# A change to a kernel

A Trainium2 kernel in Tile for eight cores. Each change is traced through the code before it is run; then its result is given, and at the end why.

## The inputs

From the reference program:

~~~python
D_MODEL = 1024
BATCH = 1
SEQ = 1024
DEPTH = 1
HEAD_DIM = 64
ROPE_THETA = 10000.0
NORM_EPS = 1e-6
NEG_INF = -1e30
BIG = 1e4
NSA_HEADS = 8
NSA_KV_HEADS = 2
NSA_GROUP = NSA_HEADS // NSA_KV_HEADS
CMP_BLOCK = 32
CMP_STRIDE = 16
CMP_HIDDEN = 256
SLC_BLOCK = 64
SLC_TOPN = 8
SLC_LOCAL = 2
WINDOW = 512
NSA_QCHUNK = 64
DSA_HEADS = 8
IDX_HEADS = 4
IDX_DIM = 64
DSA_TOPK_MAX = 256
DSA_QCHUNK = 128
D_FF = -(-8 * D_MODEL // (3 * 256)) * 256
IN_SPLIT = (
    NSA_HEADS * HEAD_DIM,
    NSA_KV_HEADS * HEAD_DIM,
    NSA_KV_HEADS * HEAD_DIM,
    NSA_KV_HEADS * HEAD_DIM,
    NSA_KV_HEADS * HEAD_DIM,
    NSA_KV_HEADS * HEAD_DIM,
    NSA_KV_HEADS * HEAD_DIM,
    3 * NSA_HEADS,
    DSA_HEADS * HEAD_DIM,
    HEAD_DIM,
    HEAD_DIM,
    IDX_HEADS * IDX_DIM,
    IDX_DIM,
    IDX_HEADS,
    2 * D_MODEL,
)
D_IN = sum(IN_SPLIT)
kernel_name = 'hybrid_nsa_dsa_gated_block'
_drawn_inputs = setup_float32
def setup_float32(seed: int = 0) -> dict:
    key = jax.random.key(0)
    ks = jax.random.split(key, 17)
    f32 = jnp.float32
    def w(k, shape, fan_in):
        return jax.random.normal(k, shape, f32) * fan_in ** -0.5
    def gain(k, shape):
        return 1.0 + 0.05 * jax.random.normal(k, shape, f32)
    return {
        'x': jax.random.normal(ks[0], (BATCH, SEQ, D_MODEL), f32),
        'norm_mix': gain(ks[1], (DEPTH, D_MODEL)),
        'w_in': w(ks[2], (DEPTH, D_MODEL, D_IN), D_MODEL),
        'cmp_pos_k': 0.1 * jax.random.normal(ks[3], (DEPTH, CMP_BLOCK, HEAD_DIM), f32),
        'cmp_w1_k': w(ks[4], (DEPTH, CMP_BLOCK * HEAD_DIM, CMP_HIDDEN), CMP_BLOCK * HEAD_DIM),
        'cmp_w2_k': w(ks[5], (DEPTH, CMP_HIDDEN, HEAD_DIM), CMP_HIDDEN),
        'cmp_pos_v': 0.1 * jax.random.normal(ks[6], (DEPTH, CMP_BLOCK, HEAD_DIM), f32),
        'cmp_w1_v': w(ks[7], (DEPTH, CMP_BLOCK * HEAD_DIM, CMP_HIDDEN), CMP_BLOCK * HEAD_DIM),
        'cmp_w2_v': w(ks[8], (DEPTH, CMP_HIDDEN, HEAD_DIM), CMP_HIDDEN),
        'w_branch_nsa': w(ks[9], (DEPTH, NSA_HEADS * HEAD_DIM, D_MODEL), NSA_HEADS * HEAD_DIM),
        'w_branch_dsa': w(ks[10], (DEPTH, DSA_HEADS * HEAD_DIM, D_MODEL), DSA_HEADS * HEAD_DIM),
        'w_out': w(ks[11], (DEPTH, D_MODEL, D_MODEL), D_MODEL),
        'norm_ffn': gain(ks[12], (DEPTH, D_MODEL)),
        'w_gate': w(ks[13], (DEPTH, D_MODEL, D_FF), D_MODEL),
        'w_up': w(ks[14], (DEPTH, D_MODEL, D_FF), D_MODEL),
        'w_down': w(ks[15], (DEPTH, D_FF, D_MODEL), D_FF),
        'norm_final': gain(ks[16], (D_MODEL,)),
    }
def setup_float32(seed=0):
    import zlib
    import numpy as np
    out = dict(_drawn_inputs(seed))
    spreads = {}
    factors = {'norm_mix': 3.323, 'cmp_pos_k': 8.0, 'cmp_pos_v': 3.856, 'norm_ffn': 3.703}
    for name, (base, spread) in spreads.items():
        noise = np.random.default_rng([zlib.crc32(name.encode()), seed]).standard_normal(out[name].shape)
        drawn = base * np.exp(spread * noise) if base else spread * noise
        out[name] = __import__('jax').numpy.asarray(drawn.astype(out[name].dtype))
    for name, factor in factors.items():
        out[name] = (out[name] * factor).astype(out[name].dtype)
    return out
def setup_inputs():
    return {k: jnp.asarray(v).astype(jnp.bfloat16) for k, v in setup_float32(0).items()}
~~~

## The kernel

This version passes the check below. Parts that the changes do not touch are left out, as marked.

~~~python
import ml_dtypes
import numpy as np
from concourse import bass, mybir
from concourse.libnrt import PhysicalAddress, get_dma_mask_from_physical
from concourse.replica_groups import logical_to_physical_core_id
F32 = mybir.dt.float32
F16 = mybir.dt.float16
BF = mybir.dt.bfloat16
U16 = mybir.dt.uint16
I32 = mybir.dt.int32
AF = mybir.ActivationFunctionType
OP = mybir.AluOpType
AX = mybir.AxisListType
# ... lines 14 to 18 left out
def _tables():
# ... lines 20 to 35 left out
    add = np.where(~adm, -1e30, np.where(forced, 1e4, 0.0)).astype(np.float32)
# ... lines 37 to 56 left out
    ident = np.eye(128, dtype=np.float16)
# ... lines 58 to 66 left out
def kernel(tc, ins, outs):
# ... lines 68 to 81 left out
    PS_ = tc.tile_pool(name="ps", bufs=1, space=bass.MemoryType.PSUM)
    AT = tc.tile_pool(name="att", bufs=1, side="right")
    with P_ as sb, W_ as wp, PS_ as ps:
        at = AT.__enter__()
# ... lines 86 to 101 left out
        def big(name="big"):
            return ps.tile([128, 1024], F32, name=name, tag="big", bufs=2)
        def bank(name="st"):
            return ps.tile([128, 512], F32, name=name, tag="st", bufs=3)
        def trb(shape, dt=F16, name="tr"):
            return ps.tile(shape, dt, name=name, tag="st", bufs=3)
        def bc(ap, axis, shape):
            return ap.unsqueeze(axis).to_broadcast(shape)
# ... lines 110 to 123 left out
        qall = at.tile([128, 6, 512], F16, name="qall")
        qtail = at.tile([128, 2, 256], F16, name="qtail")
        ident = c16[:, 0:128]
        E4 = c16[:, 128:640]
# ... lines 128 to 133 left out
        hm = small[:, 193:197]
# ... lines 135 to 156 left out
        wbr = [wload(ins[n][0].rearrange("(k p) c -> p k c", p=128), (4, 1024)) for n in ("w_branch_nsa", "w_branch_dsa")]
        wo_v = ins["w_out"][0].rearrange("(k p) c -> p k c", p=128)
        wo = [wload(wo_v[:, 4 * a:4 * a + 4, :], (4, 1024)) for a in range(2)]
        w2 = tp.tile([128, 2, 2, 64], BF, name="w2")
# ... lines 161 to 177 left out
        def mm(out, terms, first=True, last=True):
            n = len(terms)
            for i, (l, r_) in enumerate(terms):
                pe.matmul(out, lhsT=l, rhs=r_, start=(first and i == 0), stop=(last and i == n - 1), skip_group_check=True)
        def rope(dst, z, cs, nh, eng=None, after=None):
            dve = eng or nc.vector
            t2 = tp.tile([128, 8, 64], F32, name="ropet", tag="xT1k" if eng else "ropet", bufs=1)
            c = bc(cs[:, 0:32], 1, [128, nh, 32])
            s_ = bc(cs[:, 32:64], 1, [128, nh, 32])
# ... lines 187 to 211 left out
        def n_T(src, a, tag, copy):
            pt = ps.tile([128, 8, 128], F16, name="xT", tag="st", bufs=3)
# ... lines 214 to 252 left out
        act.copy(out=sendi[:], in_=ptk[:])
# ... lines 254 to 270 left out
        for part, dst in ((0, iqT), (1, iqL)):
# ... lines 272 to 278 left out
        act.copy(out=kcp[:, 4:6, :], in_=z0[:, 2:4, :])
# ... lines 280 to 290 left out
        act.copy(out=send1[:], in_=ptc[:].rearrange("p c d -> p (c d)"))
# ... lines 292 to 294 left out
        act.copy(out=kz[:, 0:2, :], in_=z2[:, 0:2, :])
        act.copy(out=kz[:, 2:4, :], in_=z2[:, 4:6, :])
        act.copy(out=kz[:, 4:5, :], in_=z2[:, 8:9, :])
# ... lines 298 to 303 left out
        def index_mm(h):
# ... lines 305 to 307 left out
            rl = tp.tile([128, 1024], F32, name="rl", tag="rl", bufs=2)
            act.activation(out=rl[:], in_=pi[:], func=AF.Relu)
            if h == 0:
                dve.tensor_scalar(out=score[:], in0=rl[:], scalar1=iw[:, 0:1], scalar2=None, op0=OP.mult)
            else:
                dve.scalar_tensor_tensor(out=score[:], in0=rl[:], scalar=iw[:, h:h + 1], in1=score[:], op0=OP.mult, op1=OP.add)
        index_mm(0)
        act.copy(out=send3[:, 0:2, 0:64], in_=z2[:, 2:4, :])
        act.copy(out=send3[:, 2:4, 0:64], in_=z2[:, 6:8, :])
        act.copy(out=send3[:, 4:5, 0:64], in_=z2[:, 9:10, :])
        index_mm(1)
        index_mm(2)
        pkt = trb([64, 5, 128], name="pkt")
        for c in range(5):
            pe.transpose(out=pkt[:, c, :], in_=k16[:, c, :], identity=ident)
        act.copy(out=send2[:], in_=pkt[:])
# ... lines 324 to 331 left out
        V = r3[:].rearrange("p r (c d) -> p r c d", c=5)
        ROUNDS = 12
        ra = at.tile([128, 1], F32, name="ra")
        sn = at.tile([128, 1024], F32, name="sn")
        s16 = at.tile([128, 1024], F16, name="s16")
        nb0 = at.tile([128, 1], F32, name="nb0")
        pool.memset(nb0[:], 0.0)
        pre0 = at.tile([128, 1], F32, name="pre0")
        pool.memset(pre0[:], -0.5)
        cnt0 = at.tile([128, 1], F32, name="cnt0")
        rs_ = {"u": nb0, "pre": pre0, "k": 0}
        def normalise_scores():
            dve.tensor_reduce(out=ra[:], in_=score[:], axis=AX.X, op=OP.max, apply_absolute_value=True)
            dve.tensor_scalar(out=ra[:], in0=ra[:], scalar1=1e-30, scalar2=None, op0=OP.max)
            dve.reciprocal(out=ra[:], in_=ra[:])
            dve.scalar_tensor_tensor(out=sn[:], in0=score[:], scalar=ra[:, 0:1], in1=cneg, op0=OP.mult, op1=OP.add)
        def rnd():
            k = rs_["k"]
            assert k < ROUNDS
            rs_["k"] = k + 1
            sj = at.tile([128, 1024], F16, name="sj", tag="sj")
            cnt = at.tile([128, 1], F32, name="cnt", tag="cnt", bufs=2) if k else cnt0
            act.activation(out=sj[:], in_=(s16 if k else sn)[:], func=AF.Sign, scale=2.0 ** max(k - 1, 0), bias=rs_["u"][:, 0:1], accum_out=cnt[:])
            u = at.tile([128, 1], F32, name="u", tag="u", bufs=2)
            pool.tensor_scalar(out=u[:], in0=cnt[:], scalar1=float(2 * TOPK - S), scalar2=rs_["pre"][:, 0:1], op0=OP.is_lt, op1=OP.add)
            pre = at.tile([128, 1], F32, name="pre", tag="pre", bufs=2)
            pool.tensor_scalar(out=pre[:], in0=u[:], scalar1=2.0, scalar2=-0.5, op0=OP.mult, op1=OP.add)
            rs_["u"], rs_["pre"] = u, pre
        zq_ = tp.tile([128, 1024], F16, name="zeq", tag="a1")
        zr = tp.tile([128, 1024], F16, name="zrank", tag="a2")
        n0 = at.tile([128, 1], F32, name="n0")
        def zeros_0():
            dve.tensor_scalar(out=zq_[:], in0=sn[:], scalar1=0.0, scalar2=None, op0=OP.is_equal)
        def zeros_a():
            dve.tensor_tensor_scan(out=zr[:], data0=zq_[:], data1=zq_[:], initial=1024.0, op0=OP.add, op1=OP.max)
        def zeros_w():
            dve.tensor_scalar(out=n0[:], in0=zr[:, 1023:1024], scalar1=cnt0[:, 0:1], scalar2=2.0, op0=OP.subtract, op1=OP.mult)
            dve.tensor_scalar(out=n0[:], in0=n0[:], scalar1=1024.0, scalar2=None, op0=OP.add)
            dve.scalar_tensor_tensor(out=zq_[:], in0=zr[:], scalar=-4.0, in1=zq_[:], op0=OP.mult, op1=OP.mult)
        def zeros_b():
            dve.scalar_tensor_tensor(out=sn[:], in0=zq_[:], scalar=n0[:, 0:1], in1=sn[:], op0=OP.add, op1=OP.min)
        KO = [0, 256, 768, 1536, 2560]
        KD = at.tile([128, 2560], F16, name="KD")
# ... lines 375 to 378 left out
        def topk():
            hi_ = at.tile([128, 1], F32, name="hi_")
            dve.tensor_scalar(out=hi_[:], in0=rs_["u"][:], scalar1=-2.0 ** (1 - ROUNDS), scalar2=2.0 ** -ROUNDS, op0=OP.mult, op1=OP.add)
            zk_ = at.tile([128, 1024], F16, name="zk_")
            need = at.tile([128, 1], F32, name="need")
            dve.tensor_scalar(out=zk_[:], in0=s16[:], scalar1=hi_[:, 0:1], scalar2=0.0, op0=OP.is_gt, op1=OP.add, accum_out=need[:])
            dve.scalar_tensor_tensor(out=score[:], in0=zk_[:], scalar=-8.0, in1=sn[:], op0=OP.mult, op1=OP.add)
            t8 = at.tile([128, 8], F32, name="t8")
            dve.max(out=t8[:], in_=score[:])
            yield
            dve.tensor_scalar(out=need[:], in0=need[:], scalar1=-1.0, scalar2=float(TOPK), op0=OP.mult, op1=OP.add)
            dve.tensor_scalar(out=need[:], in0=need[:], scalar1=8.0, scalar2=None, op0=OP.min)
            o8 = at.tile([128, 8], F32, name="o8")
            th = at.tile([128, 1], F32, name="th")
            dve.scalar_tensor_tensor(out=o8[:], in0=iota8, scalar=need[:, 0:1], in1=t8[:], op0=OP.is_equal, op1=OP.mult, accum_out=th[:])
            dve.tensor_scalar(out=th[:], in0=th[:], scalar1=-2.0, scalar2=None, op0=OP.max)
            for j in range(4):
                a, b = 32 * j, 32 * j + 32
                dve.tensor_scalar(out=KD[96:128, KO[j]:KO[j + 1]], in0=sn[a:b, 0:256 * (j + 1)], scalar1=th[a:b, 0:1], scalar2=None, op0=OP.is_lt)
# ... lines 398 to 401 left out
        def q_mm(name, terms):
            zqs[name] = bank("zq" + name)
            mm(zqs[name][:], terms)
        def q_rope(name):
            rqs[name] = tp.tile([128, 8, 64], F32, name="rq", tag="rq", bufs=2)
            rope(rqs[name][:], zqs[name][:].rearrange("p (h d) -> p h d", d=64), csq, 8)
            q16s[name] = tp.tile([128, 8, 64], F16, name="q16", tag="q16", bufs=2)
            dve.tensor_copy(out=q16s[name][:], in_=rqs[name][:])
        def q_rope_pool(name):
            zs = tp.tile([128, 8, 64], F32, name="zs", tag="xT0k")
            act.copy(out=zs[:].rearrange("p h d -> p (h d)"), in_=zqs[name][:])
            rqs[name] = tp.tile([128, 8, 64], F32, name="rq", tag="rq", bufs=2)
            rope(rqs[name][:], zs[:], csq, 8, eng=pool)
            q16s[name] = tp.tile([128, 8, 64], F16, name="q16", tag="q16", bufs=2)
            pool.tensor_copy(out=q16s[name][:], in_=rqs[name][:])
        def q_turn(src):
            pt = trb([64, 8, 128], name="pt")
            for h in range(8):
                pe.transpose(out=pt[:, h, :], in_=src[:, h, :], identity=ident)
            return pt
        def q_out(pt, c, g):
            act.copy(out=qall[0:64, c + g, :].rearrange("p (j h i) -> p h j i", j=4, h=4),
                     in_=pt[:, 4 * g:4 * g + 4, :].rearrange("p h (j i) -> p h j i", j=4))
        th_a = tp.tile([128, 24], F32, name="th_a")
        ga = tp.tile([128, 24], F16, name="ga")
        ga32 = tp.tile([128, 24], F32, name="ga32")
# ... lines 428 to 433 stand in the diff
        def gate_a():
# ... lines 435 to 444 stand in the diff
        def gm(c, half):
            if half == 0:
                pgms[c] = bank("pgm")
            mm(pgms[c][:], [(qh[:, k, :], wG[c][:, k, :]) for k in range(4 * half, 4 * half + 4)], first=half == 0, last=half == 1)
        def gm_out(c):
            act.activation(out=sg[:, 512 * c:512 * c + 512], in_=pgms[c][:], func=AF.Tanh, scale=0.5)
        phs, pbs, bias = {}, {}, {}
        gel = tp.tile([128, 4, 128], F32, name="gel", tag="a3")
        g16 = tp.tile([128, 4, 128], F16, name="g16")
        glo = tp.tile([128, 2, 128], F16, name="glo")
        def c_bias(a):
            pb = ps.tile([128, 4], F32, name="pb", tag="o", bufs=1)
            for hc in range(2):
                mm(pb[:, hc:hc + 1], [(w1[a][:, l, 128 * hc:128 * hc + 128], post[:, a, l:l + 1]) for l in range(16)])
# ... lines 459 to 462 left out
        def c_mm(a, hc):
            if hc == 0:
                phs[a] = bank("ph")
            terms = [(l, c0) for l in range(16) for c0 in ((0, 2) if a == 0 else (4,))]
            for i, (l, c0) in enumerate(terms):
                o = phs[a][:, 256 * hc:256 * hc + 256].rearrange("p (g n) -> p g n", g=2)[:, :, (1 if l < 8 else 0):(65 if l < 8 else 64)]
                mv = r1[:].rearrange("p r (c m e) -> p c r m e", c=6, e=8)[:, c0:c0 + 2, :, :, l % 8]
                pe.matmul(o.rearrange("p g (r m) -> p g r m", r=8), lhsT=w1[a][:, l, 128 * hc:128 * hc + 128], rhs=mv,
                          start=(i == 0), stop=(i == len(terms) - 1), skip_group_check=True)
        def c_gelu(a):
            for hc in range(2):
                act.activation(out=gel[:, 2 * a + hc, 0:126].rearrange("p (g n) -> p g n", g=2),
                               in_=phs[a][:, 256 * hc:256 * hc + 256].rearrange("p (g n) -> p g n", g=2)[:, :, 1:64],
                               func=AF.Gelu_apprx_tanh, bias=bias[a][:, hc:hc + 1])
        def c_round(a):
            dve.tensor_copy(out=g16[:, 2 * a:2 * a + 2, 0:126], in_=gel[:, 2 * a:2 * a + 2, 0:126])
            if a == 0:
                dve.tensor_tensor(out=glo[:, :, 0:126], in0=gel[:, 0:2, 0:126], in1=g16[:, 0:2, 0:126], op=OP.subtract)
        kch = tp.tile([64, 2, 64], F16, name="kch")
        kcl = tp.tile([64, 2, 64], F16, name="kcl")
        pool.memset(kch[:], 0.0)
        pool.memset(kcl[:], 0.0)
        vcs = tp.tile([64, 2, 64], F16, name="vcs")
        def c_keys():
            pkc = trb([64, 512], F32, name="pkc")
            mm(pkc[:, 0:126], [(w2[:, 0, hc, :], s_[:, hc, 0:126]) for hc in range(2) for s_ in (g16, glo)])
            pk_ = pkc[:, 0:126].rearrange("p (g n) -> p g n", g=2)
# ... lines 490 to 499 stand in the diff
        zc = tp.tile([128, 8], F32, name="zc")
        pc16 = tp.tile([128, 8, 64], F16, name="pc16")
        pcs = tp.tile([128, 2, 64], F32, name="pcs")
        bs = tp.tile([128, 2, 16], F32, name="bs")
        selb = tp.tile([128, 2, 16], F32, name="selb")
        m8 = tp.tile([128, 2, 8], F32, name="m8")
        sadd = tp.tile([128, 2, 64], F16, name="sadd")
        pool.memset(sadd[:], 0.0)
        acc = at.tile([128, 2, 4, 64], F32, name="acc")
        pT = tp.tile([64, 2, 512], F16, name="pT", tag="xhik")
        pos = []
        def cmp_scores():
            psc = bank("psc")
            for h in range(8):
                g = h // 4
                mm(psc[:, 64 * h:64 * h + 64], [(qFh[:, h, :], kch[:, g, :]), (qFl[:, h, :], kch[:, g, :]), (qFh[:, h, :], kcl[:, g, :])])
            dve.tensor_tensor(out=sc[:], in0=psc[:].rearrange("p (h n) -> p h n", h=8), in1=bc(cmask, 1, [128, 8, 64]), op=OP.add)
            dve.tensor_reduce(out=mxc[:], in_=sc[:], axis=AX.X, op=OP.max)
            dve.tensor_tensor(out=sc[:], in0=sc[:], in1=bc(mxc[:], 2, [128, 8, 64]), op=OP.subtract)
        def cmp_exp():
            act.activation(out=ec[:], in_=sc[:], func=AF.Exp, scale=0.125)
        def cmp_probs():
            dve.tensor_reduce(out=zc[:], in_=ec[:], axis=AX.X, op=OP.add)
            dve.reciprocal(out=zc[:], in_=zc[:])
            dve.tensor_scalar(out=zc[:], in0=zc[:], scalar1=anyv, scalar2=None, op0=OP.mult)
            dve.tensor_tensor(out=ec[:], in0=ec[:], in1=bc(zc[:], 2, [128, 8, 64]), op=OP.mult)
            for g in range(2):
                dve.tensor_reduce(out=pcs[:, g, :], in_=ec[:, 4 * g:4 * g + 4, :].rearrange("p h n -> p n h"), axis=AX.X, op=OP.add)
            dve.tensor_reduce(out=bs[:], in_=pcs[:].rearrange("p g (j f) -> p g j f", f=4), axis=AX.X, op=OP.add)
            dve.tensor_tensor(out=bs[:, :, 1:16], in0=bs[:, :, 1:16], in1=pcs[:, :, 3:60:4], op=OP.add)
            dve.tensor_tensor(out=bs[:], in0=bs[:], in1=bc(keep, 1, [128, 2, 16]), op=OP.mult)
            dve.tensor_tensor(out=bs[:], in0=bs[:], in1=bc(addc, 1, [128, 2, 16]), op=OP.add)
            for g in range(2):
# ... lines 533 to 562 stand in the diff
        nblk = [0]
        def keys(kind, kc, j, k0, k1, K):
            if kind == "dsa":
                return KD[0:K, KO[j] + k0:KO[j] + k1]
            return kT[0:K, kc, k0 // 128:k1 // 128, :]
        def pieces(kind, qi, j, k0, k1):
            c = slice(128 * j, 128 * j + 128)
            if kind == "dsa":
                return [(k0, k1, qall[:, qi, c], 128)]
            res = []
            lo = 256 * (j - 2) + 256 if kind == "win" else 0
            if kind == "win" and j >= 2 and k0 < lo:
                res.append((k0, min(k1, lo), qtail[:, qi, 128 * (j - 2):128 * (j - 2) + 128], 128))
            a, b = max(k0, lo, 0), min(k1, 256 * j)
            if a < b:
                res.append((a, b, qall[0:96, qi, c], 96))
            a, b = max(k0, 256 * j), k1
# ... lines 580 to 676 stand in the diff
        rnd()
        act.copy(out=s16[:], in_=sn[:])
        q_mm("a", [(qh[:, k, :], wQa[:, k, :]) for k in range(8)] + [(ql[:, k, :], wQa[:, k, :]) for k in range(8)])
        gate_0()
        c_bias(0)
        rnd()
        q_rope("a")
        dve.tensor_copy(out=ga32[:], in_=zgs[0][:])
        c_bias_out(0)
# ... lines 686 to 690 left out
        rnd()
        pt = q_turn(q16s["a"])
        dve.tensor_copy(out=qFh[:], in_=pt[:])
        for g in range(2):
            dve.tensor_copy(out=qall[0:64, g, :].rearrange("p (j h i) -> p h j i", j=4, h=4),
                            in_=qFh[:, 4 * g:4 * g + 4, :].rearrange("p h (j i) -> p h j i", j=4))
        dve.tensor_copy(out=qtail[0:64, :, :], in_=qall[0:64, 0:2, 256:512])
        pt = q_turn(qlo)
        dve.tensor_copy(out=qFl[:], in_=pt[:])
        rnd()
# ... lines 701 to 706 left out
        c_mm(1, 0)
        c_mm(1, 1)
        c_keys()
        rnd()
        rnd()
        c_gelu(1)
        cmp_scores()
        zeros_b()
        rnd()
# ... lines 716 to 766 stand in the diff
        LP = tc.tile_pool(name="late", bufs=1, reuse_waits="tile")
        tp = LP.__enter__()
        oa = tp.tile([128, 2, 4, 64], F16, name="oa")
        ob = tp.tile([128, 2, 4, 64], F16, name="ob")
        m1 = tp.tile([128, 1024], F16, name="m1")
        wg_v = ins["w_gate"][0].rearrange("(k p) c -> p k c", p=128)
        wu_v = ins["w_up"][0].rearrange("(k p) c -> p k c", p=128)
        wd_v = ins["w_down"][0].rearrange("(k p) c -> p k c", p=128)
        gffn = tp.tile([128, 1024], BF, name="gffn")
        pool.dma_start(out=gffn[:], in_=ins["norm_ffn"][0:1, :].to_broadcast([128, 1024]))
        gfin = tp.tile([128, 1024], BF, name="gfin")
        pool.dma_start(out=gfin[:], in_=ins["norm_final"][:].unsqueeze(0).to_broadcast([128, 1024]))
        ffw = []
        for c in range(6):
            n = 512 if c < 5 else 256
            ffw += [(v[:, :, 512 * c:512 * c + n], (8, n)) for v in (wg_v, wu_v)]
        for a in range(6):
            nk = 4 if a < 5 else 2
            ffw.append((wd_v[:, 4 * a:4 * a + nk, :], (nk, 1024)))
# ... lines 786 to 831 stand in the diff
                mm(pys[c][:], [(obT[:, k + e, :], wbr[1][:, k + e, 512 * c:512 * c + 512]) for e in range(2)], first=k == 0, last=k == 2)
        for c in range(2):
            cs_ = slice(512 * c, 512 * c + 512)
            dve.scalar_tensor_tensor(out=m2[:, cs_], in0=sg[:, 1024 + 512 * c:1536 + 512 * c], scalar=1.0, in1=pys[c][:], op0=OP.add, op1=OP.mult)
            dve.tensor_tensor(out=m2[:, cs_], in0=m2[:, cs_], in1=m1[:, cs_], op=OP.add)
        AT.__exit__(None, None, None)
        L2 = tc.tile_pool(name="late2", bufs=1, side="right", reuse_waits="tile")
        l2 = L2.__enter__()
        hres = l2.tile([128, 1024], F32, name="hres")
# ... lines 841 to 843 left out
        pool.tensor_copy(out=identb[:], in_=ident)
# ... lines 845 to 847 left out
        def turned(src, dst, c, idn, dt):
            pt = trb([128, 4, 128], dt=dt, name="ptT")
            for k in range(4):
                pe.transpose(out=pt[:, k, :], in_=src[:, 512 * c + 128 * k:512 * c + 128 * k + 128], identity=idn)
            (dve.tensor_copy if c else act.copy)(out=dst[:, 4 * c:4 * c + 4, :], in_=pt[:])
        for c in range(2):
            turned(m2, mgT, c, ident, F16)
        ph2 = [bank("pho%d" % c) for c in range(2)]
        for a, c in ((0, 0), (0, 1), (1, 0), (1, 1)):
            mm(ph2[c][:], [(mgT[:, k, :], wo[a][:, k % 4, 512 * c:512 * c + 512]) for k in range(4 * a, 4 * a + 4)], first=a == 0, last=a == 1)
        for c in range(2):
            cs_ = slice(512 * c, 512 * c + 512)
            dve.scalar_tensor_tensor(out=hres[:, cs_], in0=ph2[c][:], scalar=0.5, in1=xq[:, cs_], op0=OP.mult, op1=OP.add)
            dve.tensor_tensor(out=hg[:, cs_], in0=hres[:, cs_], in1=gffn[:, cs_], op=OP.mult)
            turned(hg, hT, c, identb[:], BF)
            act.activation(out=junk2[:, cs_], in_=hres[:, cs_], func=AF.Square, accum_out=ss2[:, c:c + 1])
        dve.tensor_tensor(out=ssh[:], in0=ss2[:, 0:1], in1=ss2[:, 1:2], op=OP.add)
# ... lines 865 to 875 left out
        for c in range(6):
            n = 512 if c < 5 else 256
            wg, wu = ffw[2 * c], ffw[2 * c + 1]
            pf = big("pf")
            mm(pf[:, 0:n], [(hT[:, k, :], wg[:, k, :]) for k in range(8)])
            mm(pf[:, 512:512 + n], [(hT[:, k, :], wu[:, k, :]) for k in range(8)])
            sl = tp.tile([128, 512], F32, name="sl", tag="sl", bufs=2)
            act.activation(out=sl[:, 0:n], in_=pf[:, 0:n], func=AF.Silu, scale=rh)
            dve.scalar_tensor_tensor(out=ffa[:, 512 * c:512 * c + n], in0=pf[:, 512:512 + n], scalar=rh, in1=sl[:, 0:n], op0=OP.mult, op1=OP.mult)
            pt = trb([128, 4, 128], name="paT")
            for k in range(n // 128):
                pe.transpose(out=pt[:, k, :], in_=ffa[:, 512 * c + 128 * k:512 * c + 128 * k + 128], identity=ident)
            dve.tensor_copy(out=aT[:, 4 * c:4 * c + n // 128, :], in_=pt[:, 0:n // 128, :])
# ... lines 889 to 892 left out
        for c, (lo, hi) in enumerate(((0, 512), (512, 800), (800, 1024))):
            cs_ = slice(lo, hi)
            pd = bank("pd%d" % c)[:, 0:hi - lo]
            mm(pd, [(aT[:, k, :], ffw[12 + k // 4][:, k % 4, cs_]) for k in range(22)])
            dve.tensor_tensor(out=hres[:, cs_], in0=pd, in1=hres[:, cs_], op=OP.add)
            act.activation(out=junk2[:, cs_], in_=hres[:, cs_], func=AF.Square, accum_out=ss3[:, c:c + 1])
        ssf = tp.tile([128, 1], F32, name="ssf")
        dve.tensor_reduce(out=ssf[:], in_=ss3[:], axis=AX.X, op=OP.add)
        rf = rsqrt_(ssf[:], "o", False)
        for c, (lo, hi) in enumerate(OC):
            dve.scalar_tensor_tensor(out=snds[c], in0=hres[:, lo:hi], scalar=rf, in1=gfin[:, lo:hi], op0=OP.mult, op1=OP.mult)
# ... lines 904 to 929 left out
~~~

## The check

Each version is built for the chip and then run in the instruction-level simulator with its race detector on. The run must end, and the outputs must be finite and agree with the reference within bounds. A version can fail by a data race, a semaphore race, a deadlock, NaN or inf, wrong values, a read of memory that it has not written, or a refusal by the build. The simulator fills memory that was never written with NaN and refuses most reads of bytes that still belong to an earlier tile. Tile gives a tile its slot at its first write; tiles of one tag take their slots in the order in which the code first writes them, while other ready work may be reordered; a deadlock over slots is found when the kernel is built.

## Change 1, to the kernel above

~~~diff
--- before.py
+++ after.py
@@ -428,6 +428,7 @@
         gtmp = tp.tile([128, 24, 4], F32, name="gtmp")
         gsel = at.tile([128, 4, 3, 2], F32, name="gsel")
         zgs = []
+        hold = {}
         def gate_0():
             zgs.append(trb([128, 24], F32, name="zga"))
             mm(zgs[0][:], [(qh[:, k, :], wK1[:, k, 256:280]) for k in range(8)])
@@ -435,10 +436,11 @@
             act.activation(out=th_a[:], in_=ga32[:], func=AF.Tanh, scale=0.5)
             dve.tensor_scalar(out=ga[:], in0=th_a[:], scalar1=0.5, scalar2=0.5, op0=OP.mult, op1=OP.add)
         def gate_b():
-            pg = trb([128, 4, 24], F32, name="pg")
+            hold["pg"] = trb([128, 4, 24], F32, name="pg")
             for j in range(4):
-                pe.matmul(pg[:, j, :], lhsT=E4[:, 128 * j:128 * j + 128], rhs=ga[:], start=True, stop=True, skip_group_check=True)
-            dve.tensor_tensor(out=gtmp[:], in0=pg[:].rearrange("p j (a h) -> p (j a) h", h=4), in1=bc(hm, 1, [128, 24, 4]), op=OP.mult)
+                pe.matmul(hold["pg"][:, j, :], lhsT=E4[:, 128 * j:128 * j + 128], rhs=ga[:], start=True, stop=True, skip_group_check=True)
+        def gate_out():
+            dve.tensor_tensor(out=gtmp[:], in0=hold["pg"][:].rearrange("p j (a h) -> p (j a) h", h=4), in1=bc(hm, 1, [128, 24, 4]), op=OP.mult)
             dve.tensor_reduce(out=gsel[:].rearrange("p j b g -> p (j b g)"), in_=gtmp[:], axis=AX.X, op=OP.add)
         sg = sb.tile([128, 2048], F16, name="sg")
         pgms = {}
@@ -490,10 +492,11 @@
             dve.tensor_copy(out=kch[:, :, 0:63], in_=pk_)
             dve.tensor_tensor(out=kcl[:, :, 0:63], in0=pk_, in1=kch[:, :, 0:63], op=OP.subtract)
         def c_values():
-            pvc = trb([64, 128], F32, name="pvc")
+            hold["pvc"] = trb([64, 128], F32, name="pvc")
             for g in range(2):
-                mm(pvc[0:63, 64 * g:64 + 64 * g], [(g16[:, 2 + hc, 63 * g:63 * g + 63], w2[:, 1, hc, :]) for hc in range(2)])
-            act.copy(out=vcs[0:63, :, :], in_=pvc[0:63, :].rearrange("p (g d) -> p g d", g=2))
+                mm(hold["pvc"][0:63, 64 * g:64 + 64 * g], [(g16[:, 2 + hc, 63 * g:63 * g + 63], w2[:, 1, hc, :]) for hc in range(2)])
+        def c_values_out():
+            act.copy(out=vcs[0:63, :, :], in_=hold["pvc"][0:63, :].rearrange("p (g d) -> p g d", g=2))
         sc = tp.tile([128, 8, 64], F32, name="sc", tag="xT0k")
         mxc = tp.tile([128, 8], F32, name="mxc")
         ec = tp.tile([128, 8, 64], F32, name="ec", tag="xT1k")
@@ -533,30 +536,34 @@
                 dve.max(out=m8[:, g, :], in_=bs[:, g, :])
                 dve.match_replace(out=selb[:, g, :], in_to_replace=m8[:, g, :], in_values=bs[:, g, :], imm_value=-3e38)
             dve.tensor_scalar(out=sadd[:, :, 1:17], in0=selb[:], scalar1=-2e38, scalar2=NEG, op0=OP.is_ge, op1=OP.mult)
-        def slc_rows():
-            for g in range(2):
-                pse = bank("pse")
-                pe.matmul(pse[64:128, :], lhsT=sadd[:, g, :], rhs=E4, start=True, stop=True, skip_group_check=True)
-                act.copy(out=qall[64:96, 2 + g, :], in_=pse[64:96, :])
+        def slc_mm(g):
+            hold["pse%d" % g] = bank("pse")
+            pe.matmul(hold["pse%d" % g][64:128, :], lhsT=sadd[:, g, :], rhs=E4, start=True, stop=True, skip_group_check=True)
+        def slc_out(g):
+            act.copy(out=qall[64:96, 2 + g, :], in_=hold["pse%d" % g][64:96, :])
         def cmp_round():
             pool.tensor_copy(out=pc16[:], in_=ec[:])
         def cmp_turn():
-            ppt = trb([64, 8, 128], name="ppt")
+            hold["ppt"] = trb([64, 8, 128], name="ppt")
             for h in range(8):
-                pe.transpose(out=ppt[:, h, :], in_=pc16[:, h, :], identity=ident)
+                pe.transpose(out=hold["ppt"][:, h, :], in_=pc16[:, h, :], identity=ident)
+        def cmp_turn_out():
             for g in range(2):
                 act.copy(out=pT[:, g, :].rearrange("p (j h i) -> p h j i", j=4, h=4),
-                         in_=ppt[:, 4 * g:4 * g + 4, :].rearrange("p h (j i) -> p h j i", j=4))
-        def cmp_out():
-            po = bank("po")
+                         in_=hold["ppt"][:, 4 * g:4 * g + 4, :].rearrange("p h (j i) -> p h j i", j=4))
+        def cmp_pv():
+            hold["po"] = po = bank("po")
             for g in range(2):
                 for j in range(4):
                     pe.matmul(po[:, 64 * (4 * g + j):64 * (4 * g + j) + 64], lhsT=pT[0:63, g, 128 * j:128 * j + 128], rhs=vcs[0:63, g, :], start=True, stop=True, skip_group_check=True)
+        def cmp_out():
             for g in range(2):
-                t = at.tile([128, 4, 64], F32, name="ct", tag="ft", bufs=2)
-                dve.tensor_tensor(out=t[:], in0=po[:, 256 * g:256 * g + 256].rearrange("p (j d) -> p j d", j=4),
+                hold["ct%d" % g] = t = at.tile([128, 4, 64], F16, name="ct", tag="ct", bufs=2)
+                dve.tensor_tensor(out=t[:], in0=hold["po"][:, 256 * g:256 * g + 256].rearrange("p (j d) -> p j d", j=4),
                                   in1=bc(gsel[:, :, 0, g], 2, [128, 4, 64]), op=OP.mult)
-                pool.tensor_tensor(out=acc[:, g, :, :], in0=acc[:, g, :, :], in1=t[:], op=OP.add)
+        def cmp_add():
+            for g in range(2):
+                pool.tensor_tensor(out=acc[:, g, :, :], in0=acc[:, g, :, :], in1=hold["ct%d" % g][:], op=OP.add)
         zst = [at.tile([128, 4, 65], F16, name="zst%d" % a) for a in range(6)]
         for a in range(6):
             pool.memset(zst[a][:], 0.0)
@@ -580,97 +587,97 @@
             if a < b:
                 res.append((a, b, qall[:, qi, c], 128))
             return res
-        def s_phase(B):
-            kind, qi, kc, _ = B
-            st = zst[nblk[0]]
-            nblk[0] += 1
+        def s_mm(b, j):
+            kind, qi, kc, _ = BL[b]
+            lo_k = max(0, 256 * (j - 2)) if kind == "win" else 0
+            n = 256 * (j + 1) - lo_k
+            t = hold["s", b, j] = (bank if j < 2 else big)("s%d" % j)
+            for a in range(0, n, 512):
+                for k0, k1, q, K in pieces(kind, qi, j, lo_k + a, lo_k + min(n, a + 512)):
+                    pe.matmul(t[:, k0 - lo_k:k1 - lo_k], lhsT=q, rhs=keys(kind, kc, j, k0, k1, K), start=True, stop=True, skip_group_check=True)
+        def s_max(b, j):
+            n = 256 * (j + 1) - (max(0, 256 * (j - 2)) if BL[b][0] == "win" else 0)
+            dve.tensor_reduce(out=zst[b][:, j, 64:65], in_=hold["s", b, j][:, 0:n], axis=AX.X, op=OP.max, negate=True)
+        def r_mm(b):
+            pr = hold["r", b] = trb([65, 512], F32, name="pr")
             for j in range(4):
-                lo_k = max(0, 256 * (j - 2)) if kind == "win" else 0
-                n = 256 * (j + 1) - lo_k
-                t, off = (bank if j < 2 else big)("s%d" % j), 0
-                for a in range(0, n, 512):
-                    for k0, k1, q, K in pieces(kind, qi, j, lo_k + a, lo_k + min(n, a + 512)):
-                        pe.matmul(t[:, off + k0 - lo_k:off + k1 - lo_k], lhsT=q, rhs=keys(kind, kc, j, k0, k1, K),
-                                  start=True, stop=True, skip_group_check=True)
-                dve.tensor_reduce(out=st[:, j, 64:65], in_=t[:, off:off + n], axis=AX.X, op=OP.max, negate=True)
-            return st
-        def r_phase(B, st):
-            kind, qi, kc, _ = B
-            pr = trb([65, 512], F32, name="pr")
-            for j in range(4):
-                pe.matmul(pr[:, 128 * j:128 * j + 128], lhsT=st[:, j, :], rhs=ident, start=True, stop=True, skip_group_check=True)
-            act.copy(out=qall[64:65, qi, :], in_=pr[64:65, :])
+                pe.matmul(pr[:, 128 * j:128 * j + 128], lhsT=zst[b][:, j, :], rhs=ident, start=True, stop=True, skip_group_check=True)
+        def r_out(b):
+            kind, qi, _, _ = BL[b]
+            act.copy(out=qall[64:65, qi, :], in_=hold["r", b][64:65, :])
             if kind == "win":
-                act.copy(out=qtail[64:65, qi, :], in_=pr[64:65, 256:512])
-        def t_phase(B):
-            kind, qi, kc, fin = B
-            o_ = ps.tile([128, 4, 65], F32, name="o", tag="o", bufs=1)
-            def pv(p, j1, pt):
-                for e in range(2):
-                    for j in range(p, j1):
-                        pe.matmul(o_[:, j, :], lhsT=pt[:, e, 128 * (j - p):128 * (j - p) + 128], rhs=V[:, 2 * p + e, kc, :],
-                                  start=(p == 0 and e == 0 and j == 0), stop=(p == 3 and e == 1), skip_group_check=True)
-            late = None
-            for p in range(4):
-                j1 = min(4, p + 3) if kind == "win" else 4
-                w = 128 * (j1 - p)
-                s_ = (big if p < 2 else bank)("sT")[:].rearrange("p (e c) -> p e c", e=2)
-                for e in range(2):
-                    kt = 2 * p + e
-                    run = []
-                    for j in range(p, j1):
-                        for k0, k1, q, K in pieces(kind, qi, j, 128 * kt, 128 * kt + 128):
-                            run.append((j, q, K))
-                    i = 0
-                    while i < len(run):
-                        j, q, K = run[i]
-                        m = i + 1
-                        if K == 96:
-                            while m < len(run) and run[m][2] == 96:
-                                m += 1
-                            q = qall[0:96, qi, 128 * j:128 * (j + m - i)]
-                        pe.matmul(s_[:, e, 128 * (j - p):128 * (j - p + m - i)], lhsT=keys(kind, kc, j, 128 * kt, 128 * kt + 128, K),
-                                  rhs=q, start=True, stop=True, skip_group_check=True)
-                        i = m
-                pt = at.tile([128, 2, 512], F16, name="pt", tag="pt", bufs=3)
-                act.activation(out=pt[:, :, 0:w], in_=s_[:, :, 0:w], func=AF.Exp, scale=0.125)
-                if late:
-                    pv(*late)
-                late = (p, j1, pt)
-                yield
-            pv(*late)
+                act.copy(out=qtail[64:65, qi, :], in_=hold["r", b][64:65, 256:512])
+        def j_end(b, p):
+            return min(4, p + 3) if BL[b][0] == "win" else 4
+        def t_mm(b, p):
+            kind, qi, kc, _ = BL[b]
+            s_ = hold["t", b, p] = (big if p < 2 else bank)("sT")[:].rearrange("p (e c) -> p e c", e=2)
+            for e in range(2):
+                kt = 2 * p + e
+                run = []
+                for j in range(p, j_end(b, p)):
+                    for k0, k1, q, K in pieces(kind, qi, j, 128 * kt, 128 * kt + 128):
+                        run.append((j, q, K))
+                i = 0
+                while i < len(run):
+                    j, q, K = run[i]
+                    m = i + 1
+                    if K == 96:
+                        while m < len(run) and run[m][2] == 96:
+                            m += 1
+                        q = qall[0:96, qi, 128 * j:128 * (j + m - i)]
+                    pe.matmul(s_[:, e, 128 * (j - p):128 * (j - p + m - i)], lhsT=keys(kind, kc, j, 128 * kt, 128 * kt + 128, K),
+                              rhs=q, start=True, stop=True, skip_group_check=True)
+                    i = m
+        def t_exp(b, p):
+            w = 128 * (j_end(b, p) - p)
+            pt = hold["p", b, p] = at.tile([128, 2, 512], F16, name="pt", tag="pt", bufs=3)
+            act.activation(out=pt[:, :, 0:w], in_=hold["t", b, p][:, :, 0:w], func=AF.Exp, scale=0.125)
+        def t_pv(b, p):
+            if p == 0:
+                hold["o", b] = ps.tile([128, 4, 65], F32, name="o", tag="o", bufs=1)
+            o_, pt = hold["o", b], hold["p", b, p]
+            for e in range(2):
+                for j in range(p, j_end(b, p)):
+                    pe.matmul(o_[:, j, :], lhsT=pt[:, e, 128 * (j - p):128 * (j - p) + 128], rhs=V[:, 2 * p + e, BL[b][2], :],
+                              start=(p == 0 and e == 0 and j == 0), stop=(p == 3 and e == 1), skip_group_check=True)
+        def t_fin(b):
             rz = at.tile([128, 4], F32, name="rz", tag="rz", bufs=2)
-            dve.reciprocal(out=rz[:], in_=o_[:, :, 64])
-            fin(o_, rz)
+            dve.reciprocal(out=rz[:], in_=hold["o", b][:, :, 64])
+            BL[b][3](hold["o", b], rz)
         def fin_nsa(branch, g, last):
             def f(o_, rz):
                 dve.tensor_tensor(out=rz[:], in0=rz[:], in1=gsel[:, :, branch, g], op=OP.mult)
                 if not last:
                     dve.tensor_tensor(out=acc[:, g, :, :], in0=o_[:, :, 0:64], in1=bc(rz[:], 2, [128, 4, 64]), op=OP.mult)
                     return
-                t = at.tile([128, 4, 64], F32, name="ft", tag="ft", bufs=2)
+                t = at.tile([128, 4, 64], F16, name="ft", tag="ft", bufs=2)
                 dve.tensor_tensor(out=t[:], in0=o_[:, :, 0:64], in1=bc(rz[:], 2, [128, 4, 64]), op=OP.mult)
-                pool.tensor_tensor(out=oa[:, g, :, :], in0=acc[:, g, :, :], in1=t[:], op=OP.add)
+                hold["ft%d" % g] = t
             return f
+        def oa_add(g):
+            pool.tensor_tensor(out=oa[:, g, :, :], in0=acc[:, g, :, :], in1=hold["ft%d" % g][:], op=OP.add)
         def fin_dsa(g):
             def f(o_, rz):
                 dve.tensor_tensor(out=ob[:, g, :, :], in0=o_[:, :, 0:64], in1=bc(rz[:], 2, [128, 4, 64]), op=OP.mult)
             return f
-        def to_T(o, d, g):
-            po_ = bank("poT")
+        def to_T(o, g):
+            hold["poT"] = po_ = bank("poT")
             for j in range(4):
                 for a in range(2):
                     pe.matmul(po_[64 * a:64 * a + 64, 0:256].rearrange("p (c t) -> p c t", c=2)[:, :, 32 * j:32 * j + 32],
                               lhsT=o[:, g, j, :], rhs=pick[:, a, :], start=True, stop=True, skip_group_check=True)
+            return po_
+        def to_T_out(po_, d, g):
             act.copy(out=d[:, 2 * g:2 * g + 2, :].rearrange("p c t -> p (c t)"), in_=po_[:, 0:256])
-        def branch(oT, w, dst, gate):
-            py = big("py")
+        def branch_nsa():
+            hold["py"] = py = big("py")
             for c in range(2):
-                mm(py[:, 512 * c:512 * c + 512], [(oT[:, k, :], w[:, k, 512 * c:512 * c + 512]) for k in range(4)])
-            dve.scalar_tensor_tensor(out=dst, in0=gate, scalar=1.0, in1=py[:], op0=OP.add, op1=OP.mult)
-        BW = [("win", g, 2 + g, fin_nsa(2, g, False)) for g in range(2)]
-        BS = [("slc", 2 + g, g, fin_nsa(1, g, True)) for g in range(2)]
-        BD = [("dsa", 4 + g, 4, fin_dsa(g)) for g in range(2)]
+                mm(py[:, 512 * c:512 * c + 512], [(oaT[:, k, :], wbr[0][:, k, 512 * c:512 * c + 512]) for k in range(4)])
+        def branch_nsa_out():
+            dve.scalar_tensor_tensor(out=m1[:], in0=sg[:, 0:1024], scalar=1.0, in1=hold["py"][:], op0=OP.add, op1=OP.mult)
+        BL = ([("win", g, 2 + g, fin_nsa(2, g, False)) for g in range(2)] + [("slc", 2 + g, g, fin_nsa(1, g, True)) for g in range(2)]
+              + [("dsa", 4 + g, 4, fin_dsa(g)) for g in range(2)])
         q_mm("b", [(qh[:, k, :], wQb[:, k, :]) for k in range(8)])
         q_rope_pool("b")
         normalise_scores()
@@ -716,51 +723,115 @@
         dve.tensor_copy(out=qall[0:64, 2:4, :], in_=qall[0:64, 0:2, :])
         c_round(1)
         rnd()
-        st0 = s_phase(BW[0])
+        rnd()
+        s_mm(1, 1)
+        s_mm(0, 0)
+        s_mm(0, 3)
+        cmp_exp()
+        s_max(0, 3)
+        s_mm(0, 2)
+        s_max(0, 2)
+        s_max(0, 0)
+        s_mm(0, 1)
+        s_max(0, 1)
+        r_mm(0)
+        rnd()
+        cmp_probs()
+        r_out(0)
+        t_mm(0, 0)
+        t_mm(0, 3)
+        t_mm(0, 1)
+        s_max(1, 1)
+        t_mm(0, 2)
+        t_exp(0, 0)
+        t_pv(0, 0)
+        t_exp(0, 1)
+        s_mm(1, 3)
+        t_exp(0, 3)
+        s_mm(1, 2)
+        slc_mm(0)
+        t_pv(0, 1)
+        s_max(1, 3)
+        t_exp(0, 2)
         gate_b()
-        cmp_exp()
-        rnd()
-        rnd()
-        rnd()
-        st1 = s_phase(BW[1])
-        r_phase(BW[0], st0)
-        rnd()
-        cmp_probs()
-        t0 = t_phase(BW[0])
-        next(t0)
-        next(t0)
-        r_phase(BW[1], st1)
+        slc_mm(1)
+        gate_out()
+        t_pv(0, 2)
+        slc_out(0)
+        s_max(1, 2)
+        cmp_round()
         gm(0, 0)
-        next(t0)
+        s_mm(1, 0)
+        slc_out(1)
+        rnd()
+        s_max(1, 0)
+        s_mm(2, 3)
+        s_mm(3, 3)
+        t_pv(0, 3)
+        r_mm(1)
+        s_max(2, 3)
+        r_out(1)
+        s_mm(2, 1)
         gm(0, 1)
+        t_mm(1, 2)
+        s_max(3, 3)
+        s_mm(2, 2)
+        s_max(2, 1)
         gm_out(0)
-        next(t0)
-        t1 = t_phase(BW[1])
-        next(t1)
-        next(t0, None)
-        next(t1)
-        slc_rows()
-        st2 = s_phase(BS[0])
-        cmp_round()
-        next(t1)
-        gm(1, 0)
-        next(t1)
-        gm(1, 1)
-        gm_out(1)
-        next(t1, None)
-        st3 = s_phase(BS[1])
-        r_phase(BS[0], st2)
-        c_values()
+        t_mm(1, 1)
+        s_max(2, 2)
+        s_mm(2, 0)
+        s_mm(3, 1)
+        t_exp(1, 2)
+        s_max(2, 0)
         cmp_turn()
+        rnd()
+        s_mm(3, 0)
+        s_max(3, 1)
+        s_max(3, 0)
+        s_mm(3, 2)
+        t_exp(1, 1)
+        r_mm(2)
+        r_out(2)
+        s_max(3, 2)
+        t_mm(1, 0)
         pt = q_turn(q16s["b"])
+        t_fin(0)
+        t_mm(2, 0)
+        t_exp(1, 0)
+        gm(2, 0)
+        t_pv(1, 0)
+        tk = topk()
+        next(tk)
+        t_pv(1, 1)
         q_out(pt, 4, 0)
         q_out(pt, 4, 1)
-        tk = topk()
-        t2 = t_phase(BS[0])
-        next(t2)
-        next(t2)
-        next(tk)
+        cmp_turn_out()
+        t_mm(1, 3)
+        gm(2, 1)
+        t_pv(1, 2)
+        t_exp(1, 3)
+        t_pv(1, 3)
+        t_mm(2, 3)
+        gm_out(2)
+        t_mm(2, 1)
+        c_values()
+        gm(1, 0)
+        t_exp(2, 0)
+        gm(1, 1)
+        c_values_out()
+        t_exp(2, 3)
+        cmp_pv()
+        next(tk, None)
+        gm_out(1)
+        t_fin(1)
+        s_mm(4, 3)
         cmp_out()
+        s_mm(4, 1)
+        r_mm(3)
+        t_pv(2, 0)
+        t_exp(2, 1)
+        r_out(3)
         EP.__exit__(None, None, None)
         W2_ = tc.tile_pool(name="wts2", bufs=6, reuse_waits="tile")
         w2p = W2_.__enter__()
@@ -786,46 +857,87 @@
         ffw = [wload(v, sh, wp=w2p if 3 <= i < 9 else wp) for i, (v, sh) in enumerate(ffw)]
         oaT = tp.tile([128, 4, 128], F16, name="oaT")
         obT = tp.tile([128, 4, 128], F16, name="obT")
-        r_phase(BS[1], st3)
-        next(t2)
-        next(t2)
-        t3 = t_phase(BS[1])
-        next(t3)
-        next(t2, None)
-        next(tk, None)
-        next(t3)
-        gm(2, 0)
-        st4 = s_phase(BD[0])
-        next(t3)
-        gm(2, 1)
-        gm_out(2)
-        to_T(oa, oaT, 0)
-        next(t3)
-        next(t3, None)
-        r_phase(BD[0], st4)
-        st5 = s_phase(BD[1])
-        t4 = t_phase(BD[0])
-        next(t4)
+        s_max(4, 3)
+        t_mm(2, 2)
+        t_pv(2, 1)
+        t_mm(3, 1)
+        t_exp(2, 2)
+        s_mm(4, 0)
+        t_mm(3, 2)
+        s_mm(4, 2)
+        t_pv(2, 2)
+        cmp_add()
+        t_pv(2, 3)
+        t_exp(3, 1)
+        t_mm(3, 0)
+        s_max(4, 1)
+        s_max(4, 0)
+        s_max(4, 2)
+        s_mm(5, 0)
+        s_max(5, 0)
+        t_fin(2)
+        t_exp(3, 2)
+        s_mm(5, 1)
+        t_mm(3, 3)
+        s_mm(5, 3)
+        t_exp(3, 0)
+        r_mm(4)
+        s_mm(5, 2)
+        r_out(4)
+        t_pv(3, 0)
+        oa_add(0)
+        t_pv(3, 1)
+        s_max(5, 1)
+        t_mm(4, 3)
+        t_pv(3, 2)
+        s_max(5, 2)
+        t_mm(4, 2)
+        t_exp(3, 3)
+        t_pv(3, 3)
+        pa0 = to_T(oa, 0)
+        s_max(5, 3)
+        t_exp(4, 3)
+        t_mm(4, 0)
+        t_exp(4, 2)
+        t_fin(3)
+        t_exp(4, 0)
+        to_T_out(pa0, oaT, 0)
         gm(3, 0)
-        next(t4)
+        oa_add(1)
+        r_mm(5)
+        t_mm(4, 1)
+        r_out(5)
+        t_pv(4, 0)
+        pa1 = to_T(oa, 1)
+        t_exp(4, 1)
+        t_mm(5, 1)
+        t_pv(4, 1)
+        t_pv(4, 2)
+        t_mm(5, 2)
+        t_mm(5, 0)
+        t_pv(4, 3)
+        t_exp(5, 1)
         gm(3, 1)
+        to_T_out(pa1, oaT, 1)
+        t_mm(5, 3)
+        t_exp(5, 0)
+        t_exp(5, 2)
+        t_fin(4)
+        t_pv(5, 0)
+        t_exp(5, 3)
+        t_pv(5, 1)
+        t_pv(5, 2)
+        t_pv(5, 3)
+        t_fin(5)
+        branch_nsa()
+        pb1 = to_T(ob, 1)
+        to_T_out(pb1, obT, 1)
+        branch_nsa_out()
+        pb0 = to_T(ob, 0)
+        to_T_out(pb0, obT, 0)
         gm_out(3)
-        r_phase(BD[1], st5)
-        next(t4)
-        to_T(oa, oaT, 1)
-        next(t4)
-        t5 = t_phase(BD[1])
-        next(t5)
-        next(t4, None)
-        next(t5)
-        branch(oaT, wbr[0], m1[:], sg[:, 0:1024])
-        next(t5)
-        to_T(ob, obT, 0)
-        next(t5)
-        next(t5, None)
         m2 = tp.tile([128, 1024], F16, name="m2")
         mgT = tp.tile([128, 8, 128], F16, name="mgT")
-        to_T(ob, obT, 1)
         pys = [bank("py%d" % c) for c in range(2)]
         for k in (0, 2):
             for c in range(2):
~~~

### Trace

1. Hunks in the diff's order.
 - `hold = {}` is added.
 - `gate_b` splits into `gate_b` and `gate_out` (tile `pg`, tag "st").
 - `c_values` splits off `c_values_out` (`pvc`, "st").
 - `slc_rows` becomes `slc_mm` and `slc_out`. `cmp_turn` and `cmp_out` split into `cmp_turn`, `cmp_turn_out`, `cmp_pv`, `cmp_out` and `cmp_add`. `ct` goes from F32 in tag "ft" to F16 in tag "ct".
 - `s_phase`, `r_phase` and the `t_phase` generator become per-piece functions indexed by block b. `ft` becomes F16, and `oa_add`, `to_T_out`, `branch_nsa` and `branch_nsa_out` appear.
 - Two hunks replace the interleaving by a flat call list, before and after `EP.__exit__`.

2. Names. Every `hold` key is written before it is read: `gate_b` before `gate_out`, `slc_mm(0)` before `slc_out(0)`, `cmp_turn` before `cmp_turn_out`, `c_values` before `c_values_out`, `cmp_pv` before `cmp_out`. `BL` indexes 0,1 win, 2,3 slc, 4,5 dsa, and `zst` has six tiles, so `zst[b]` fits. `oa` and `ob` are bound after `EP.__exit__`. Their first uses, `oa_add(0)` and `t_fin(4)`, come after that.

3. Rounds. `ROUNDS = 12` with `assert k < ROUNDS`. Printed calls before the list number 8, counting the one after `c_round(1)`. The list adds four: one at once, one after `r_mm(0)`, one after `slc_out(1)`, one after `cmp_turn()`. That makes 12, as the old list did, and all precede `next(tk)`, which reads `rs_["u"]`. The count is met.

4. Row 64 of `qall`. Scores must be taken before `r_out(b)` writes the negative maximum, and `t_mm(b, ...)` after it.
 - b=0: maxima 3,2,0,1, then `r_mm(0)`, `r_out(0)`, `t_mm(0, 0)`.
 - b=1: maxima 1,3,2,0, then `r_mm(1)`, `r_out(1)`, `t_mm(1, 2)`.
 - b=2: 3,1,2,0, then `r_mm(2)`. b=3: 3,1,0,2, then `r_mm(3)`. b=4: 3,1,0,2. b=5: 0,1,2,3.
 Is any `t_mm` early? `t_mm(2, 0)` follows `r_out(2)`, `t_mm(3, 1)` follows `r_out(3)`, `t_mm(4, 3)` follows `r_out(4)`, and `t_mm(5, 1)` follows `r_out(5)`. None is.

5. Mask and DSA inputs. `s_mm(2, 3)` and `s_mm(3, 3)` read rows 64:96 of slots 2 and 3. Both `slc_out` calls stand earlier, and `slc_mm` follows `cmp_probs()`, which writes `sadd`. `s_mm(4, 3)` reads `KD` and `qall[:, 4]`. `next(tk, None)` and `q_out(pt, 4, 0)` precede it.

6. Tag "big", two slots, in code order: s03, s02, t00, t01, s13, s12, s23, s33, s22, t11, s32, t10, t20, t21, s43, t31, s42, t30, s53, s52, t40, t41, t51, t50, py. Are at most two live each time?
 - s13: `t_exp(0, 0)` and `t_exp(0, 1)` are done.
 - s22: `s_max(2, 3)` and `s_max(3, 3)` are done.
 - s32: only t11 is live. t20: t10. t21: t20. s43: only t21, as `t_exp(2, 0)` is done.
 - t31: `t_exp(2, 1)` and `s_max(4, 3)` are done. t30: only s42, after `t_exp(3, 1)`.
 - s53: only t30. s52: only s53. t41: `t_exp(4, 0)` is done. t51: `t_exp(4, 1)` is done.
 Every slot is freed by an earlier line.

7. Tag "st", three slots, tight spots. Live set after each write:
 - s11,s00; s11,s01; s11,r0; s11,t03; t03,t02; t02,pse0; pse0,pg; pse0,pg,pse1 (3).
 - pse1,pgm0,s10 (3); `slc_out(1)` and `s_max(1, 0)` free two, then r1. pgm0,s21,t12 (3).
 - t12,s20,s31 (3); s31,ppt,s30 (3); ppt,r2; ppt,qt,pgm2 (3). `q_out` and `cmp_turn_out` then free two.
 - pgm2,t13; pgm2,t23; t23,pvc,pgm1 (3); `c_values_out` and `t_exp(2, 3)`, then po.
 - s41,r3; s41,t22; s41,s40,t32 (3); t32,s50; s51,t33,r4 (3); t33,t43,t42 (3); t43,t42,poT (3).
 - pgm3,r5; pgm3,poT,t52 (3); after `to_T_out(pa1, oaT, 1)` pgm3,t52,t53 (3); later poT tiles beside pgm3.
 Never four. All waits for slots of the tags "st", "big", "pt" and "o" point to earlier lines, so reordering of other ready work cannot close a cycle over them: each tag keeps code order.

8. Tag "pt", three slots. t_exp(1,2), (1,1), (1,0) fill three, and `t_pv(1, 0)`, (1,1), (1,2) empty them before `t_exp(1, 3)`. t_exp(4,3), (4,2), (4,0) fill three, and `t_pv(4, 0)` precedes `t_exp(4, 1)`. t_exp(5,1), (5,0), (5,2) fill three, and `t_pv(5, 0)` precedes `t_exp(5, 3)`. Enough.

9. Tag "o", one slot. `t_fin(0)` precedes `t_pv(1, 0)`, and likewise 1/2, 2/3, 3/4, 4/5. Could p run out of order, given that exps do? `start` is set only for p=0, e=0, j=0, and the pv calls go 0,1,2,3 for every b. The Trainium skill's PSUM page says first_mm clears the whole bank's bits on the 32-partition quadrants that the matmul writes (here all four), after which an unflagged matmul overwrites a column whose bit is clear. So win's j=3, first met at p=1, overwrites and then adds. Values hold.

10. Accumulation across split groups. `gm(c, 0)` starts and `gm(c, 1)` follows, for c of 0, 2 and 3 with other tiles' matmuls between. Those lie in other banks, since every "st" tile takes its own. The order 0,2,1,3 changes no data, and each `gm_out` precedes its reader: `gm_out(0)` and `gm_out(1)` before `branch_nsa_out`, `gm_out(2)` and `gm_out(3)` before the `m2` lines.

11. `acc`, `ct`, `ft`. `t_fin(0)` and `t_fin(1)` write `acc`, `cmp_add` adds after them, and `oa_add` reads after that. `cmp_out` needs `gsel` (`gate_out`, earlier) and `vcs`, `pT` through `cmp_pv`, after both their copies. Two `ct` tiles stay live in two slots until `cmp_add`; two `ft` tiles fit likewise. Space: old 2×1024 B; new 2×512 + 2×512 = 2048 B, unchanged. Pool operands `acc` (F32) and F16 `ct`/`ft` lie in SBUF, so GpSimd never touches PSUM. The F16 rounding costs about 5e-4 relative on terms rounded to F16 in `oa` anyway.

12. Pools. Is a tile of the closed early pool first read later than before? After `EP.__exit__` the list reads in SBUF, beside the late pool's own tiles, `acc`, `ct`, `ft`, `rz`, `gsel`, `KD`, `qall`, `pt`, `zst`, all from `at`, plus `sg`, `wbr`, `V`, `kT`, `qh`, `wG`, `ident` and `pick`, which the old tail also read there. `topk` and the compressed branch's `pT`, `vcs` now finish before it. The declarations of `pick` and `wG` are left out.

13. Tail. `to_T(oa, 0)` follows `oa_add(0)`, `to_T(oa, 1)` follows `oa_add(1)`, and both out-copies precede `branch_nsa()`. `to_T(ob, 1)` and `to_T(ob, 0)` follow `t_fin(5)` and `t_fin(4)`, and `obT` is complete before `pys`.

14. Weighing: no fault was found. The riskiest new access is the write of t52 or t53 in "st" with pgm3 held open. The line `to_T_out(pa1, oaT, 1)` before `t_mm(5, 3)` closes it. The change is expected to pass.

Verdict before the run: it passes the check (chance of passing: 91 in 100).

### Result

The version passed the check.

## Why change 1 passed

A near version was refused by the build:

~~~text
ValueError: Not enough space for pool "late" with 18.03125 kb per partition, max_allocated=0 in MemoryType.SB. There was 16.03125 kb per partition left
Pool allocated at kernel.py:964
~~~

From that version to this one:

~~~diff
--- before.py
+++ after.py
@@ -559,5 +559,5 @@
         def cmp_out():
             for g in range(2):
-                hold["ct%d" % g] = t = at.tile([128, 4, 64], F32, name="ct", tag="ct", bufs=2)
+                hold["ct%d" % g] = t = at.tile([128, 4, 64], F16, name="ct", tag="ct", bufs=2)
                 dve.tensor_tensor(out=t[:], in0=hold["po"][:, 256 * g:256 * g + 256].rearrange("p (j d) -> p j d", j=4),
                                   in1=bc(gsel[:, :, 0, g], 2, [128, 4, 64]), op=OP.mult)
@@ -652,5 +652,5 @@
                     dve.tensor_tensor(out=acc[:, g, :, :], in0=o_[:, :, 0:64], in1=bc(rz[:], 2, [128, 4, 64]), op=OP.mult)
                     return
-                t = at.tile([128, 4, 64], F32, name="ft", tag="ft", bufs=2)
+                t = at.tile([128, 4, 64], F16, name="ft", tag="ft", bufs=2)
                 dve.tensor_tensor(out=t[:], in0=o_[:, :, 0:64], in1=bc(rz[:], 2, [128, 4, 64]), op=OP.mult)
                 hold["ft%d" % g] = t
~~~

The nearest danger is space for pool "late". The code's `t = at.tile([128, 4, 64], F32, name="ct", tag="ft", bufs=2)` let `ct` and `ft` share two slots. Each slot was 4 × 64 × 4 = 1024 B per partition, so 2048 B in all.

Now `cmp_out()` comes before `EP.__exit__` and `cmp_add()` after it. `hold["ct%d" % g]` keeps both `ct` tiles live across that gap, and the change gives `ct` a tag of its own, although `cmp_add()` comes before `t_fin(2)`, which writes the first `ft`. In F32 the two tags need 2 × 1024 + 2 × 1024 = 4096 B, which is 2048 B more in `at`.

The near version's message says "late" needs 18.03125 KiB and 16.03125 KiB were left. The shortfall is 2.0 KiB, exactly that growth. The lines that differ make both tiles F16: 2 × 512 + 2 × 512 = 2048 B, the old total. By that sum "late" has its 18.03125 KiB back, likely with nothing to spare; no message prints what this version has left.

The deciding rule is in the message: a pool must fit what remains per partition. The rounding stays sound: `acc` remains F32 and `oa` is F16 anyway.

The other risk, a cycle over PSUM slots, is closed by the list's order. No more than three "st" tiles and two "big" tiles are live at once.

On a chip. No chip run of this version is shown, and a pass in the simulator leaves that open.

The trace in hindsight. Step 11 decided the case: "old 2×1024 B; new 2×512 + 2×512 = 2048 B, unchanged" recounts correctly, and the near version's 2.0 KiB shortfall confirms that this sum was what mattered. The trace took it as routine, though, and named the "st" write of t52 or t53 as the riskiest. Steps 6 to 8 recount as stated: two "big", three "st" and three "pt" slots suffice. The build and run settle the doubts on slot deadlock and on the F16 values. Step 12 leans on left-out lines for `pick` and `wG`, and says so.

To carry over. When a change gives a tile of a shared tag a tag of its own, add up both tags' bytes: a pool opened later may have no room for the growth.
